# A change to a kernel

A Trainium2 kernel in Tile. Each change is traced through the code before it is run; then its result is given, and at the end why.

## The reference

~~~python
import math
import jax, jax.numpy as jnp
from jax import lax
import numpy as np
D_MODEL = 1024
BATCH = 1
SEQ = 1024
DEPTH = 2
CHUNK = 64
MEM_LEN = 256
N_MIXERS = 2
N_A = (DEPTH + 1) // 2
N_B = DEPTH // 2
D_LRU = D_MODEL // 2
LRU_BLOCKS = 8
LRU_BLK = D_LRU // LRU_BLOCKS
CONV_WIDTH = 4
LRU_C = 8.0
FOX_HEADS = 8
FOX_HD = 64
FOX_WIDTH = FOX_HEADS * FOX_HD
Q_BLOCK = 128
XA_HEADS = 4
XA_HD = 128
XA_WIDTH = XA_HEADS * XA_HD
D_FF = 4 * D_MODEL
EPS = 1e-6
NEG_INF = -1e30
kernel_name = "hybrid_rglru_fox_memxattn_trunk"
def rms_norm(x, g):
    xf = x.astype(jnp.float32)
    y = xf * lax.rsqrt(jnp.mean(xf * xf, axis=-1, keepdims=True) + EPS)
    return (y * g.astype(jnp.float32)).astype(x.dtype)
def _lin_combine(left, right):
    a1, b1 = left
    a2, b2 = right
    return a1 * a2, a2 * b1 + b2
def rglru_group(h, w_in, conv_w, conv_b, w_r, b_r, w_i, b_i, lam):
    B, S, _ = h.shape
    proj = h @ w_in
    u, gate, xq = jnp.split(proj, [D_LRU, 2 * D_LRU], axis=-1)
    u = lax.conv_general_dilated(
        u, conv_w[:, None, :].astype(u.dtype), window_strides=(1,),
        padding=[(CONV_WIDTH - 1, 0)], dimension_numbers=("NWC", "WIO", "NWC"),
        feature_group_count=D_LRU) + conv_b
    ub = u.reshape(B, S, LRU_BLOCKS, LRU_BLK)
    r = jax.nn.sigmoid(jnp.einsum("bsnc,ncd->bsnd", ub, w_r).reshape(B, S, D_LRU) + b_r)
    i = jax.nn.sigmoid(jnp.einsum("bsnc,ncd->bsnd", ub, w_i).reshape(B, S, D_LRU) + b_i)
    log_a = -LRU_C * r.astype(jnp.float32) * jax.nn.softplus(-lam.astype(jnp.float32))
    a = jnp.exp(log_a)
    b = jnp.sqrt(-jnp.expm1(2.0 * log_a)) * (i.astype(jnp.float32) * u.astype(jnp.float32))
    _, hs = lax.associative_scan(_lin_combine, (a, b), axis=1)
    y = hs.astype(h.dtype) * jax.nn.gelu(gate, approximate=True)
    return y, xq
def fox_group(h, w_in, b_f, q_gain, k_gain):
    B, S, _ = h.shape
    n_qb = S // Q_BLOCK
    proj = h @ w_in
    q, k, v, f_logit, xq = jnp.split(
        proj, [FOX_WIDTH, 2 * FOX_WIDTH, 3 * FOX_WIDTH, 3 * FOX_WIDTH + FOX_HEADS], axis=-1)
    q = rms_norm(q.reshape(B, S, FOX_HEADS, FOX_HD), q_gain)
    k = rms_norm(k.reshape(B, S, FOX_HEADS, FOX_HD), k_gain)
    v = v.reshape(B, S, FOX_HEADS, FOX_HD)
    log_f = jax.nn.log_sigmoid(f_logit.astype(jnp.float32) + b_f.astype(jnp.float32))
    c = jnp.cumsum(log_f, axis=1).transpose(0, 2, 1)
    kh = k.transpose(0, 2, 1, 3)
    vh = v.transpose(0, 2, 1, 3)
    q_blocks = q.reshape(B, n_qb, Q_BLOCK, FOX_HEADS, FOX_HD).transpose(1, 0, 3, 2, 4)
    c_blocks = c.reshape(B, FOX_HEADS, n_qb, Q_BLOCK).transpose(2, 0, 1, 3)
    q_pos = jnp.arange(S, dtype=jnp.int32).reshape(n_qb, Q_BLOCK)
    k_pos = jnp.arange(S, dtype=jnp.int32)
    scale = 1.0 / math.sqrt(FOX_HD)
    def one_block(args):
        qb, cb, pos = args
        s = jnp.einsum("bhqd,bhkd->bhqk", qb, kh).astype(jnp.float32) * scale
        s = s + cb[..., :, None] - c[:, :, None, :]
        s = jnp.where(pos[:, None] >= k_pos[None, :], s, NEG_INF)
        p = jax.nn.softmax(s, axis=-1)
        return jnp.einsum("bhqk,bhkd->bhqd", p.astype(vh.dtype), vh)
    o = lax.map(one_block, (q_blocks, c_blocks, q_pos))
    o = o.transpose(1, 0, 3, 2, 4).reshape(B, S, FOX_WIDTH)
    return o, xq
def memory_group(xq, mem, g_mem, w_kv, q_gain, k_gain):
    B, S, _ = xq.shape
    M = mem.shape[1]
    kv = rms_norm(mem, g_mem) @ w_kv
    k, v = jnp.split(kv, [XA_WIDTH], axis=-1)
    q = rms_norm(xq.reshape(B, S, XA_HEADS, XA_HD), q_gain)
    k = rms_norm(k.reshape(B, M, XA_HEADS, XA_HD), k_gain)
    v = v.reshape(B, M, XA_HEADS, XA_HD)
    s = jnp.einsum("bshd,bmhd->bhsm", q, k).astype(jnp.float32) * (1.0 / math.sqrt(XA_HD))
    p = jax.nn.softmax(s, axis=-1)
    o = jnp.einsum("bhsm,bmhd->bshd", p.astype(v.dtype), v)
    return o.reshape(B, S, XA_WIDTH)
def sqrelu_mlp(h, w1, w2):
    return jnp.square(jax.nn.relu(h @ w1)) @ w2
def setup_inputs(seed: int = 0) -> dict:
    key = jax.random.key(seed)
    ks = jax.random.split(key, 32)
    f32 = jnp.float32
    def nrm(k, shape, fan_in):
        return jax.random.normal(k, shape, f32) * (fan_in ** -0.5)
    def gain(k, shape):
        return 1.0 + 0.05 * jax.random.normal(k, shape, f32)
    def small(k, shape):
        return 0.02 * jax.random.normal(k, shape, f32)
    x = jax.random.normal(ks[0], (BATCH, SEQ, D_MODEL), f32)
    mem = jax.random.normal(ks[1], (BATCH, MEM_LEN, D_MODEL), f32)
    a_c = jax.random.uniform(ks[2], (N_A, D_LRU), f32, 0.9, 0.999)
    s_lam = a_c ** (1.0 / LRU_C)
    lru_lambda = jnp.log(s_lam) - jnp.log1p(-s_lam)
    return {
        "x": x,
        "mem": mem,
        "norm_mix": gain(ks[3], (DEPTH, D_MODEL)),
        "norm_mem": gain(ks[4], (DEPTH, D_MODEL)),
        "w_mem_kv": nrm(ks[5], (DEPTH, D_MODEL, 2 * XA_WIDTH), D_MODEL),
        "xa_q_gain": gain(ks[6], (DEPTH, XA_HD)),
        "xa_k_gain": gain(ks[7], (DEPTH, XA_HD)),
        "w_out": nrm(ks[8], (DEPTH, D_LRU + XA_WIDTH, D_MODEL), D_LRU + XA_WIDTH),
        "norm_mlp": gain(ks[9], (DEPTH, D_MODEL)),
        "w_mlp_in": nrm(ks[10], (DEPTH, D_MODEL, D_FF), D_MODEL),
        "w_mlp_out": nrm(ks[11], (DEPTH, D_FF, D_MODEL), D_FF),
        "w_in_a": nrm(ks[12], (N_A, D_MODEL, 2 * D_LRU + XA_WIDTH), D_MODEL),
        "conv_w": nrm(ks[13], (N_A, CONV_WIDTH, D_LRU), CONV_WIDTH),
        "conv_b": small(ks[14], (N_A, D_LRU)),
        "w_rgate": nrm(ks[15], (N_A, LRU_BLOCKS, LRU_BLK, LRU_BLK), LRU_BLK),
        "b_rgate": small(ks[16], (N_A, D_LRU)),
        "w_igate": nrm(ks[17], (N_A, LRU_BLOCKS, LRU_BLK, LRU_BLK), LRU_BLK),
        "b_igate": small(ks[18], (N_A, D_LRU)),
        "lru_lambda": lru_lambda,
        "w_in_b": nrm(ks[19], (N_B, D_MODEL, 3 * FOX_WIDTH + FOX_HEADS + XA_WIDTH), D_MODEL),
        "b_forget": jax.random.uniform(ks[20], (N_B, FOX_HEADS), f32, 1.0, 6.0),
        "fox_q_gain": gain(ks[21], (N_B, FOX_HD)),
        "fox_k_gain": gain(ks[22], (N_B, FOX_HD)),
    }
def reference(x, mem, norm_mix, norm_mem, w_mem_kv, xa_q_gain, xa_k_gain, w_out,
              norm_mlp, w_mlp_in, w_mlp_out, w_in_a, conv_w, conv_b, w_rgate, b_rgate,
              w_igate, b_igate, lru_lambda, w_in_b, b_forget, fox_q_gain, fox_k_gain):
    for layer in range(DEPTH):
        h = rms_norm(x, norm_mix[layer])
        j = layer // N_MIXERS
        if layer % N_MIXERS == 0:
            y_mix, xq = rglru_group(h, w_in_a[j], conv_w[j], conv_b[j], w_rgate[j], b_rgate[j],
                                    w_igate[j], b_igate[j], lru_lambda[j])
        else:
            y_mix, xq = fox_group(h, w_in_b[j], b_forget[j], fox_q_gain[j], fox_k_gain[j])
        y_mem = memory_group(xq, mem, norm_mem[layer], w_mem_kv[layer],
                             xa_q_gain[layer], xa_k_gain[layer])
        x = x + jnp.concatenate([y_mix, y_mem], axis=-1) @ w_out[layer]
        x = x + sqrelu_mlp(rms_norm(x, norm_mlp[layer]), w_mlp_in[layer], w_mlp_out[layer])
    return x
_drawn_inputs = setup_inputs
def setup_inputs(seed=0):
    import zlib
    import numpy as np
    out = dict(_drawn_inputs(seed))
    spreads = {}
    factors = {'norm_mem': 8.0,
     'xa_q_gain': 8.0,
     'xa_k_gain': 8.0,
     'b_rgate': 34.062,
     'b_igate': 29.835,
     'fox_q_gain': 22.446,
     'fox_k_gain': 22.699}
    for name, (base, spread) in spreads.items():
        noise = np.random.default_rng([zlib.crc32(name.encode()), seed]).standard_normal(out[name].shape)
        drawn = base * np.exp(spread * noise) if base else spread * noise
        out[name] = __import__('jax').numpy.asarray(drawn.astype(out[name].dtype))
    for name, factor in factors.items():
        out[name] = (out[name] * factor).astype(out[name].dtype)
    return out
~~~

## The kernel

This version passes the check below. Parts that the changes do not touch are left out, as marked.

~~~python
import math
from collections import deque
from contextlib import ExitStack
import concourse.bass as bass
import concourse.tile as tile
from concourse import mybir
from concourse.masks import make_identity
from concourse._compat import with_exitstack
F32 = mybir.dt.float32
F32R = mybir.dt.float32r
I32 = mybir.dt.int32
AF = mybir.ActivationFunctionType
ALU = mybir.AluOpType
AX = mybir.AxisListType
PSUM = bass.MemoryType.PSUM
DRAM = bass.MemoryType.DRAM
P = 128
S = 1024
D = 1024
H = 512
KD = 8
M = 256
DFF = 4096
EPS = 1e-6
# ... lines 25 to 27 left out
MAGIC = 12582912.0
BIG = 3.0e38
GELU_C = math.sqrt(2.0 / math.pi)
PCOLS = {}
def _layout():
    n = 0
    for name, w in (
        ("gmix0", 8), ("gmix1", 8), ("gmem0", 8), ("gmem1", 8), ("gmlp0", 8), ("gmlp1", 8),
        ("xq0", 1), ("xq1", 1), ("xk0", 1), ("xk1", 1), ("conv", 16), ("convb", 4),
        ("br", 4), ("bi", 4), ("lam", 4), ("fq", 1), ("fk", 1), ("bf", 8),
    ):
        PCOLS[name] = (n, w)
        n += w
    return n
NPAR = _layout()
class Slots:
    def __init__(self, tiles):
        self.free_ = deque(tiles)
        self.low = len(tiles)
    def get(self):
        t = self.free_.popleft()
        self.low = min(self.low, len(self.free_))
        return t
    def put(self, *ts):
        for t in ts:
            self.free_.append(t)
def drain(g):
    for _ in g:
        pass
def advance(g, n=1):
    live = True
    for _ in range(n):
        if next(g, StopIteration) is StopIteration:
            live = False
            break
    return live
def weave(main, side, rate):
    acc = 0.0
    for _ in main:
        acc += rate
        k = int(acc)
        acc -= k
        advance(side, k)
def chain(*gs):
    for g in gs:
        yield from g
PRM = {
    "nz": 4,
    "xorder": 0,
    "in_a0": 0.3, "xq0": 0.7, "in_u1": 1.0,
    "in_g1": 1.0, "xq1": 1.0, "op0": 1.0, "op1": 0.3,
    "fp00": 1.0, "mid": 1.2, "fp10": 0.8, "fp11": 1.0, "opx": 0.8, "opl": 0.5,
    "cp_xa0": 0, "cp_xa1": 0, "cp_xb0": 0, "cp_xb1": 0, "cp_f00": 0, "cp_f01": 0, "cp_f10": 0, "cp_f11": 0,
    "cp_kv0": 0, "cp_kv1": 0,
    "pa": (1, 3), "pb0": (), "pb1": (), "pb2": (), "pm0": (), "pm1": (),
}
class Builder:
    NR = 58
    NF = 25
    FW = 515
    PB = {"pj": 2, "s": 2, "pt": 3, "o": 1}
    def __init__(self, ctx, tc, ins, out):
        self.tc, self.nc, self.ins, self.out = tc, tc.nc, ins, out
        nc = self.nc
        cst = ctx.enter_context(tc.tile_pool(name="cst", bufs=1))
        self.sm = ctx.enter_context(tc.tile_pool(name="sm", bufs=2))
        self.ps = ctx.enter_context(tc.tile_pool(name="ps", bufs=1, space=PSUM))
        self.dr = ctx.enter_context(tc.tile_pool(name="dr", bufs=1, space=DRAM))
        self.cst = cst
        self.R = Slots([cst.tile([P, 512], F32R, name=f"r{i}") for i in range(self.NR)])
        self.F = Slots([cst.tile([P, self.FW], F32, name=f"f{i}") for i in range(self.NF)])
        self.wraw = [cst.tile([P, 1056], F32, name=f"wr{i}") for i in range(2)]
        self.whi = [cst.tile([P, 1056], F32R, name=f"wh{i}") for i in range(3)]
        self.wlo = [cst.tile([P, 1056], F32R, name=f"wl{i}") for i in range(3)]
        self.par = cst.tile([P, NPAR], F32, name="par")
        nc.sync.dma_start(self.par, ins["par"])
        self.ident = cst.tile([P, P], F32, name="ident")
        make_identity(nc, self.ident)
        self.ones = cst.tile([P, P], F32, name="ones")
        nc.vector.memset(self.ones, 1.0)
        self.cD = cst.tile([P, 1], F32, name="cD")
        nc.vector.memset(self.cD, 1.0 / D)
        self.grp = None
        self.grp_prev, self.grp_cur = [], []
        self.plan = []
        self.wpos = self.wload = self.wrawn = 0
        self.rs_tok = [None, None]
# ... lines 115 to 117 left out
        self.uid = 0
        self.pool_parts = PRM["pa"]
        self.done = set()
        self.hid = {}
# ... lines 122 to 127 left out
    def nm(self, s):
        self.uid += 1
        return f"{s}_{self.uid}"
    def pc(self, name, i=0, n=1):
        a = PCOLS[name][0] + i
        return self.par[:, a:a + n]
    def psum(self, tag):
        return self.ps.tile([P, 512], F32, tag=tag, bufs=self.PB[tag], name=self.nm("ps" + tag))
    def small(self, n, tag, bufs=2):
        return self.sm.tile([P, n], F32, tag=tag, bufs=bufs, name=self.nm(tag))
    def after(self, later, earlier):
        self.tc.add_manual_dep(
            later.ins, earlier.ins.name,
            mybir.DependencyInfo(mybir.DependencyClass.NoSync, mybir.DependencyReason.DATA),
            reason="order")
    def tab(self, grp, *a, **k):
        i = self.nc.scalar.activation(*a, **k)
        if grp != self.grp:
            self.grp = grp
            self.grp_prev, self.grp_cur = self.grp_cur, []
            for p in self.grp_prev:
                self.after(i, p)
        else:
            self.after(i, self.grp_cur[0])
        self.grp_cur.append(i)
        return i
    def _wbuf(self, i, bufs):
        return bufs[i % len(bufs)][:, :self.plan[i][1]]
    def _wraw(self, upto):
        while self.wrawn < min(len(self.plan), upto):
            i = self.wrawn
            self.nc.sync.dma_start(self._wbuf(i, self.wraw), self.plan[i][0])
            self.wrawn += 1
    def _wsplit(self, upto):
        nc = self.nc
        while self.wload < min(len(self.plan), upto):
            i = self.wload
            self._wraw(i + 1)
            n = self.plan[i][1]
            parts = self.plan[i][2]
            raw, hi, lo = (self._wbuf(i, b) for b in (self.wraw, self.whi, self.wlo))
            for q in range(parts):
                s = slice(q * n // parts, (q + 1) * n // parts)
                nc.scalar.activation(hi[:, s], raw[:, s], AF.Copy)
                eng = nc.gpsimd if q in self.pool_parts else nc.vector
                eng.tensor_tensor(lo[:, s], raw[:, s], hi[:, s].bitcast(F32), ALU.subtract)
            self.wload += 1
            self._wraw(self.wload + 2)
    def wnext(self):
        i = self.wpos
        self.wpos += 1
        self._wsplit(i + 3)
        return self._wbuf(i, self.whi), self._wbuf(i, self.wlo)
    def wpair(self):
        i = self.wpos
        self.wpos += 2
        self._wsplit(i + 3)
        return [(self._wbuf(j, self.whi), self._wbuf(j, self.wlo)) for j in (i, i + 1)]
    def mm(self, out, terms):
        n = len(terms)
        for j, (a, b) in enumerate(terms):
            self.nc.tensor.matmul(out, lhsT=a, rhs=b, start=(j == 0), stop=(j == n - 1))
    def mmq(self, out, terms, q):
        n = len(terms)
        for j, (a, b) in enumerate(terms):
            self.nc.tensor.matmul(out, lhsT=a, rhs=b, start=(j == 0), stop=(j == n - 1))
            if (j + 1) % q == 0 and j + 1 < n:
                yield
    @staticmethod
    def t3(ah, al, bh, bl):
        return [(ah, bh), (ah, bl), (al, bh)]
    def rsqrt(self, v, n, tag):
        nc = self.nc
        y = self.small(n, tag)
        t = self.small(n, tag + "t")
        nc.vector.tensor_scalar(y.bitcast(I32), v.bitcast(I32), -0.5, float(0x5F3759DF), ALU.mult, ALU.add)
        for _ in range(3):
            nc.vector.tensor_tensor(t, y, y, ALU.mult)
            nc.vector.scalar_tensor_tensor(t, t, -0.5, v, ALU.mult, ALU.mult)
            nc.vector.scalar_tensor_tensor(y, t, 1.5, y, ALU.add, ALU.mult)
        return y
    def log1p_exp_negabs(self, z, n, tag):
        nc = self.nc
        V = nc.vector
# ... lines 212 to 237 left out
    def sqacc(self, k, h, xt, eng=None):
        nc = self.nc
        sq = self.F.get()
        nc.scalar.activation(sq[:, :H], xt, AF.Square)
        if k == 0:
            self.ss[h] = sq
        else:
            (eng or nc.gpsimd).tensor_tensor(self.ss[h][:, :H], self.ss[h][:, :H], sq[:, :H], ALU.add)
            self.F.put(sq)
    def split(self, xt, g, n=H):
        hi, lo = self.R.get(), self.R.get()
        self.nc.scalar.activation(hi[:, :n], xt, AF.Copy, scale=g)
        self.nc.vector.scalar_tensor_tensor(lo[:, :n], xt, g, hi[:, :n].bitcast(F32), ALU.mult, ALU.subtract)
        return hi, lo
    def split_sb(self, src, n=H):
        hi, lo = self.R.get(), self.R.get()
        self.nc.scalar.activation(hi[:, :n], src, AF.Copy)
        self.nc.vector.tensor_tensor(lo[:, :n], src, hi[:, :n].bitcast(F32), ALU.subtract)
        return hi, lo
    def norm_fin(self, h, bcast):
        drain(self.norm_fin_g(h, bcast))
    def norm_fin_g(self, h, bcast):
        nc = self.nc
        ss = self.ss[h]
        st = self.psum("o")
        for t in range(4):
            self.mm(st[:, t:t + 1], [(ss[:, t * P:(t + 1) * P], self.cD)])
        self.vx[h] = self.small(4, f"vx{h}")
        nc.vector.tensor_scalar(self.vx[h], st[:, :4], EPS, None, ALU.add)
        self.rs_tok[h] = self.rsqrt(self.vx[h], 4, f"rst{h}")
        self.F.put(ss)
        if bcast:
            yield
            dg = self.F.get()
            for t in range(4):
                nc.vector.tensor_scalar(dg[:, t * P:(t + 1) * P], self.ident, self.rs_tok[h][:, t:t + 1], None, ALU.mult)
            pb = self.psum("o")
            self.mm(pb, [(self.ones, dg[:, :H])])
            self.rsb[h] = dg
            nc.scalar.activation(dg[:, :H], pb, AF.Copy)
    def load_x(self, k, h, src):
        x = self.F.get()
        self.nc.sync.dma_start(x[:, :H], src[k, :, h * H:(h + 1) * H])
        return x
    def norm_split(self, h, g, src, stats):
        xs = self.xg[h] = []
        for k in range(8):
            x = self.load_x(k, h, src)
            if stats:
                self.sqacc(k, h, x[:, :H])
            xs.append(self.split(x[:, :H], self.pc(g, k)))
            self.F.put(x)
            yield
    def xg_free(self, h):
        for hi, lo in self.xg[h]:
            self.R.put(hi, lo)
    def tok_proj(self, xs, t, ws, n):
        ps = self.psum("pj")
        c = slice(t * P, (t + 1) * P)
        terms = []
        for k in range(8):
            wh, wl = ws[k // 4]
            s = slice((k % 4) * n, (k % 4 + 1) * n)
            terms += self.t3(xs[k][0][:, c], xs[k][1][:, c], wh[:, s], wl[:, s])
        yield from self.mmq(ps[:, :n], terms, 12)
        return ps
    def raw_stats(self, ps, raw, st, hd, dve):
        nc = self.nc
        if dve:
            nc.vector.tensor_copy(raw, ps[:, :M])
        else:
            nc.scalar.activation(raw, ps[:, :M], AF.Copy)
        sq = self.F.get()
        nc.scalar.activation(sq[:, :M], raw, AF.Square)
        nc.vector.reduce_sum(st, sq[:, :M].rearrange("p (a b) -> p a b", b=hd), AX.X)
        self.F.put(sq)
    def plan_kv(self, l, idx=range(8)):
        for c in idx:
            self.plan.append((self.ins["wkv"][l * 8 + c], 1024, 4))
    def kv(self, l):
        nc = self.nc
# ... lines 319 to 324 left out
        for i in range(4):
            a, b = self.R.get(), self.R.get()
            rel += [a, b]
            for j in range(2):
# ... lines 329 to 332 left out
                xs.append((a[:, s], b[:, s]))
            sq = ss if i == 0 else self.F.get()
            nc.scalar.activation(sq[:, :H], raw[i][:, :H], AF.Square)
            if i:
                nc.gpsimd.tensor_tensor(ss[:, :H], ss[:, :H], sq[:, :H], ALU.add)
                self.F.put(sq)
        self.F.put(*raw)
# ... lines 340 to 345 left out
        for c in range(2):
            ws = self.wpair()
            for t in range(2):
                ps = yield from self.tok_proj(xs, t, ws, M)
                self.raw_stats(ps, kn[t][:, c * M:(c + 1) * M], kst[:, t * 4 + c * 2:t * 4 + c * 2 + 2], P, PRM[f"cp_kv{l}"])
                yield
        st = self.psum("o")
# ... lines 353 to 364 left out
        for t in range(2):
            v3 = kn[t][:, :H].rearrange("p (a b) -> p a b", b=P)
            nc.vector.tensor_tensor(v3, v3, rk[:, t * 4:(t + 1) * 4].unsqueeze(2).broadcast_to([P, 4, P]), ALU.mult)
        self.vM = [(self.R.get(), self.R.get()) for _ in range(2)]
        for c in range(2):
# ... lines 370 to 383 left out
            kt = self.R.get()
            nc.scalar.activation(kt[:, :M], pt[:, :M], AF.Copy, scale=gkq)
            nc.vector.scalar_tensor_tensor(kt[:, M:], pt[:, :M], gkq, kt[:, :M].bitcast(F32), ALU.mult, ALU.subtract)
            self.kT.append(kt)
        self.F.put(*kn)
    def kv_free(self):
        self.R.put(*self.kT)
        for a, b in self.vM:
            self.R.put(a, b)
    def xq_proj(self, h, l=0):
        nc = self.nc
        raw = [self.F.get() for _ in range(4)]
        st = self.small(16, "xst", 1)
        for c in range(2):
            ws = self.wpair()
            for t in range(4):
                ps = yield from self.tok_proj(self.xg[h], t, ws, M)
                self.raw_stats(ps, raw[t][:, c * M:(c + 1) * M], st[:, t * 4 + c * 2:t * 4 + c * 2 + 2], P, PRM[f"cp_x{'ab'[l]}{h}"])
                yield
        ve = self.small(4, "fve", 1)
        nc.vector.tensor_scalar(ve, self.vx[h], EPS, None, ALU.mult)
        for t in range(4):
            s4 = st[:, t * 4:(t + 1) * 4]
            nc.vector.tensor_scalar(s4, s4, 1.0 / 128, ve[:, t:t + 1], ALU.mult, ALU.add)
        r = self.rsqrt(st, 16, "xr")
        for t in range(4):
            v3 = raw[t][:, :H].rearrange("p (a b) -> p a b", b=P)
            nc.gpsimd.tensor_tensor(v3, v3, r[:, t * 4:(t + 1) * 4].unsqueeze(2).broadcast_to([P, 4, P]), ALU.mult)
        self.xraw = raw
    def xattn(self, h):
        nc = self.nc
        raw = self.xraw
        xqs = []
        for hd in range(4):
            pt = self.psum("pt")
            for t in range(4):
                nc.tensor.transpose(pt[:, t * P:(t + 1) * P], raw[t][:, hd * P:(hd + 1) * P], self.ident)
            xqs.append(self.split_sb(pt))
            yield
        self.F.put(*raw)
        pts = [[], []]
        def scores(pr):
            for t in range(4):
                sp = self.psum("s")
                for j in range(2):
                    qh, ql = xqs[2 * pr + j]
                    kt = self.kT[2 * pr + j]
                    c = slice(t * P, (t + 1) * P)
                    self.mm(sp[:, j * M:(j + 1) * M], self.t3(qh[:, c], ql[:, c], kt[:, :M], kt[:, M:]))
                nb = self.small(2, "xnb")
                nc.vector.reduce_max(nb, sp.rearrange("p (a b) -> p a b", b=M), AX.X)
                nc.vector.tensor_scalar(nb, nb, -1.0, None, ALU.mult)
                p = self.F.get()
                sm = self.small(2, "xsm")
                for j in range(2):
# ... lines 439 to 442 left out
                for j in range(2):
                    nc.gpsimd.tensor_scalar(p[:, j * M:(j + 1) * M], p[:, j * M:(j + 1) * M], rc[:, j:j + 1], 0.0, ALU.mult, ALU.add)
                pts[pr].append(p)
                yield
# ... lines 447 to 449 left out
        def values(pr):
            pend = None
            o = None
            def pv(hd, mt, ph, pl, o):
                vh, vl = self.vM[mt]
                c = slice(hd * P, (hd + 1) * P)
                for q, (a, b) in enumerate(self.t3(vh[:, c], vl[:, c], ph, pl)):
                    nc.tensor.matmul(o, lhsT=a, rhs=b, start=(mt == 0 and q == 0), stop=(mt == 1 and q == 2))
                self.R.put(ph, pl)
                if mt == 1:
                    ys.append(self.split_sb(o))
            for j in range(2):
                hd = 2 * pr + j
                for mt in range(2):
# ... lines 464 to 466 left out
                    ph, pl = self.split_sb(pt)
                    if pend is not None:
                        pv(*pend)
                    if mt == 0:
# ... lines 471 to 477 left out
        a, b = scores(1), values(0)
        live = True
        while live:
            x1, x2 = advance(a), advance(b)
            live = x1 or x2
            yield
        yield from values(1)
    def plan_st(self, name, idx):
        for i in idx:
            self.plan.append((self.ins[name][i], 1024, 1))
    def plan_mv(self, name, idx=range(4)):
        for i in idx:
            self.plan.append((self.ins[name][i], 1024, 4))
    def proj_T(self, xs, tag="pj"):
        wh, wl = self.wnext()
        ps = self.psum(tag)
        terms = []
        for k in range(8):
            c = slice(k * P, (k + 1) * P)
            terms += self.t3(wh[:, c], wl[:, c], xs[k][0], xs[k][1])
        yield from self.mmq(ps, terms, 6)
        return ps
    def lru_init(self):
        nc = self.nc
        self.halo = [self.cst.tile([P, 3], F32, name=f"halo{m}") for m in range(4)]
        self.hsl = [self.cst.tile([P, 1], F32, name=f"hsl{m}") for m in range(4)]
        for m in range(4):
            nc.vector.memset(self.halo[m], 0.0)
    def lru_setup(self):
        nc = self.nc
        lam = self.pc("lam", 0, 4)
        L = self.log1p_exp_negabs(lam, 4, "spl")
# ... lines 510 to 512 left out
        self.sp4 = self.cst.tile([P, 4], F32, name="sp4")
        self.sp8 = self.cst.tile([P, 4], F32, name="sp8")
# ... lines 515 to 549 left out
    def lru_gate(self, h, m, ps):
        nc = self.nc
        g, t = self.F.get(), self.F.get()
        G, T = g[:, :H], t[:, :H]
        nc.vector.tensor_tensor(G, ps, self.rsb[h][:, :H], ALU.mult)
        nc.scalar.activation(T, G, AF.Square)
        nc.gpsimd.tensor_scalar(T, T, 0.044715, 1.0, ALU.mult, ALU.add)
        nc.gpsimd.tensor_tensor(T, T, G, ALU.mult)
        self.tab("e", T, T, AF.Tanh, scale=GELU_C)
        nc.vector.scalar_tensor_tensor(G, T, 1.0, G, ALU.add, ALU.mult)
        self.F.put(t)
        return g
    def lru_scan(self, h, ri):
        nc = self.nc
        V = nc.vector
# ... lines 565 to 574 left out
        for m in range(4):
# ... lines 576 to 580 left out
            V.tensor_scalar(t[:, n], t[:, n], -1.0, 2.0, ALU.mult, ALU.add)
            nc.gpsimd.tensor_tensor(r0[:, n], r0[:, n], t[:, n], ALU.mult)
            self.F.put(t)
            self.tab("q", r[:, n], r[:, n], AF.Sqrt, scale=4.0)
            yield
        ys = []
        for m in range(4):
            r, i = ri[m]
            inv = r0s[m]
            nc.gpsimd.tensor_tensor(r[:, n], r[:, n], inv[:, n], ALU.mult)
            V.tensor_tensor(i[:, n], i[:, n], r[:, n], ALU.mult)
            V.tensor_scalar(inv[:, n], inv[:, n], 2.0, -1.0, ALU.mult, ALU.add)
            V.tensor_tensor_scan(r[:, n], inv[:, n], i[:, n], 0.0 if h == 0 else self.hsl[m], ALU.mult, ALU.add)
            if h == 0:
                V.tensor_copy(self.hsl[m], r[:, 511:512])
# ... lines 596 to 599 left out
    def lru_out(self, h, gts):
        self.ymix[h] = []
        n = slice(0, H)
        for g, r in zip(gts, self.hs[h]):
            self.nc.vector.scalar_tensor_tensor(g[:, n], g[:, n], 0.5, r[:, n], ALU.mult, ALU.mult)
            self.ymix[h].append(self.split_sb(g[:, n]))
            self.F.put(g, r)
            yield
    def outproj(self, h, ks, src, dst, gain, last):
        nc = self.nc
        if last and gain is not None:
            self.xg[h] = []
            self.x[h] = []
        for m in range(8):
# ... lines 614 to 617 left out
            for i, k in enumerate(ks):
                c = slice(i * P, (i + 1) * P)
                terms += self.t3(wh[:, c], wl[:, c], *(self.ymix[h][k] if k < 4 else self.ymem[h][k - 4]))
            yield from self.mmq(ps, terms, 6)
            xv = x[:, :H]
            nc.vector.tensor_tensor(xv, xv, ps, ALU.add)
            if last:
                self.sqacc(m, h, xv, None if gain is None else nc.vector)
            if dst is not None:
                nc.sync.dma_start(dst[m, :, h * H:(h + 1) * H], xv)
            if last and gain is not None:
                self.xg[h].append(self.split(xv, self.pc(gain, m)))
                self.x[h].append(x)
            else:
                self.F.put(x)
            yield
        for k in ks:
            self.R.put(*(self.ymix[h][k] if k < 4 else self.ymem[h][k - 4]))
    def outproj2(self, h, k0, k1, src, gain, side):
        nc = self.nc
# ... lines 638 to 640 left out
        def terms(ks, ws):
            t = []
            for i, k in enumerate(ks):
                c = slice(i * P, (i + 1) * P)
                t += self.t3(ws[0][:, c], ws[1][:, c], *(self.ymix[h][k] if k < 4 else self.ymem[h][k - 4]))
            return t
        def part(ps, ks, first, last):
            ts = terms(ks, self.wnext())
            for j, (a, b) in enumerate(ts):
                nc.tensor.matmul(ps, lhsT=a, rhs=b, start=(first and j == 0), stop=(last and j == len(ts) - 1))
                if j == 5:
                    yield
        for m in range(n):
            pss.append(self.psum(tags[m]))
            yield from part(pss[m], k0, True, False)
            advance(side, 2)
            yield
        drain(side)
        self.xg[h] = []
        self.x[h] = []
        for m in range(8):
            x = self.load_x(m, h, src)
            if m == n:
                pss.append(self.psum("pj"))
                yield from part(pss[m], k0, True, False)
            yield from part(pss[m], k1, False, True)
            xv = x[:, :H]
            nc.vector.tensor_tensor(xv, xv, pss[m], ALU.add)
            self.sqacc(m, h, xv, nc.vector)
            self.xg[h].append(self.split(xv, self.pc(gain, m)))
            self.x[h].append(x)
            yield
        for k in k0 + k1:
            self.R.put(*(self.ymix[h][k] if k < 4 else self.ymem[h][k - 4]))
    def kv_gw_free(self):
        self.kv_free()
        for a, b in self.gw:
            self.R.put(a, b)
        yield
    def plan_mlp(self, l):
        w1 = [(self.ins["w1"][l * 32 + m], 1024, 1) for m in range(32)]
        w2 = [(self.ins["w2"][l * 32 + i], 1024, 1) for i in range(32)]
        self.plan += w1[0:4]
        for g in range(8):
            self.plan += w1[4 * (g + 1):4 * (g + 1) + 2]
            self.plan += w2[4 * g:4 * g + 4]
            self.plan += w1[4 * (g + 1) + 2:4 * (g + 2)]
    def mlp_z(self, m, hs, hook=None):
        nc = self.nc
        wh, wl = self.wnext()
        for h in hs:
            xs = self.xg[h]
            ps = self.psum("pj")
            terms = []
            for k in range(8):
                c = slice(k * P, (k + 1) * P)
                terms += self.t3(wh[:, c], wl[:, c], xs[k][0], xs[k][1])
            yield from self.mmq(ps, terms, 6)
            if hook is not None and h == 1:
                hook()
            r = self.F.get()
            n = slice(0, H)
            nc.vector.scalar_tensor_tensor(r[:, n], ps, 0.0, self.rsb[h][:, n], ALU.max, ALU.mult)
            hi, lo = self.R.get(), self.R.get()
            nc.scalar.activation(hi, r[:, n], AF.Square)
            nc.gpsimd.tensor_tensor(r[:, n], r[:, n], r[:, n], ALU.mult)
            nc.vector.tensor_tensor(lo, r[:, n], hi.bitcast(F32), ALU.subtract)
            self.F.put(r)
            self.hid[(m, h)] = (hi, lo)
            yield
    def mlp_early(self, nz):
        for m in range(nz):
            yield from self.mlp_z(m, (0,))
    def mlp(self, l, src, nz, nxt=None):
        nc = self.nc
        hid = self.hid
        for m in range(4):
            drain(self.mlp_z(m, (1,) if m < nz else (0, 1), (lambda: self.norm_fin(1, True)) if m == 0 else None))
        self.x[0] = [self.load_x(k, 0, src) for k in range(8)]
        for g in range(8):
            if g < 7:
                for m in range(4 * g + 4, 4 * g + 6):
                    drain(self.mlp_z(m, (0, 1)))
            else:
                for h in range(2):
                    self.xg_free(h)
                    self.F.put(self.rsb[h])
                if l == 0:
                    advance(nxt)
                    self.xg[0] = []
            for c in range(4):
                wh, wl = self.wnext()
                for d in range(2):
                    dm = 2 * c + d
                    for h in range(2):
                        ps = self.psum("pj")
                        terms = []
                        for kk in range(4):
                            s = slice(kk * M + d * P, kk * M + (d + 1) * P)
                            terms += self.t3(wh[:, s], wl[:, s], *hid[(4 * g + kk, h)])
                        self.mm(ps, terms)
                        x = self.x[h][dm][:, :H]
                        nc.vector.tensor_tensor(x, x, ps, ALU.add)
                        if g == 7:
                            if l == 0:
                                nc.sync.dma_start(self.xs[dm, :, h * H:(h + 1) * H], x)
                                self.sqacc(dm, h, x, nc.vector if h == 0 else None)
                                if h == 0:
                                    self.xg[0].append(self.split(x, self.pc("gmix1", dm)))
                            else:
                                nc.sync.dma_start(self.out[dm, :, h * H:(h + 1) * H], x)
                            self.F.put(self.x[h][dm])
            for m in range(4 * g, 4 * g + 4):
                for h in range(2):
                    self.R.put(*hid[(m, h)])
            if g < 7:
                for m in range(4 * g + 6, 4 * g + 8):
                    drain(self.mlp_z(m, (0, 1)))
    def fox_setup(self):
        nc = self.nc
        self.tri = self.cst.tile([P, P], F32, name="tri")
        nc.gpsimd.memset(self.tri, 1.0)
        nc.gpsimd.affine_select(out=self.tri, in_=self.tri, pattern=[[1, P]], base=0,
                                channel_multiplier=-1, compare_op=ALU.is_ge, fill=0.0)
        self.idr = self.cst.tile([P, P], F32R, name="idr")
        nc.scalar.activation(self.idr, self.ident, AF.Copy)
        self.msk = self.cst.tile([P, P], F32R, name="msk")
        t = self.F.get()
        nc.gpsimd.memset(t[:, :P], 0.0)
        nc.gpsimd.affine_select(out=t[:, :P], in_=t[:, :P], pattern=[[-1, P]], base=0,
                                channel_multiplier=1, compare_op=ALU.is_ge, fill=1.0e30)
        nc.scalar.activation(self.msk, t[:, :P], AF.Copy)
        self.F.put(t)
        self.gk8 = self.cst.tile([P, 1], F32, name="gk8")
        nc.vector.tensor_scalar(self.gk8, self.pc("fk"), -0.125, None, ALU.mult)
        self.cs = self.dr.tile([2, 32, P], F32, name="cscr")
        self.kscr = self.dr.tile([2, 8, 2, 64, H], F32, name="kscr")
        self.qscr = self.dr.tile([2, 8, 2, 64, H], F32, name="qscr")
        self.yscr = self.dr.tile([4, P, H], F32, name="yscr")
        self.carry = None
    def plan_fox(self, c):
        for w in ("wkb", "wqb"):
            self.plan_mv(w, (2 * c, 2 * c + 1))
        for kk in range(2):
            self.plan.append((self.ins[f"wvb{c}"][kk], 1024 if c else 1056, 4))
    def fox_proj(self, h, c):
        nc = self.nc
        xs = self.xg[h]
        rs = self.rs_tok[h]
        raw = [self.F.get() for _ in range(4)]
        st = self.small(32, "fst", 1)
        for w in range(2):
            ws = self.wpair()
            for t in range(4):
                ps = yield from self.tok_proj(xs, t, ws, M)
                self.raw_stats(ps, raw[t][:, w * M:(w + 1) * M], st[:, t * 8 + w * 4:t * 8 + w * 4 + 4], 64, PRM[f"cp_f{h}{c}"])
                yield
        ve = self.small(4, "fve", 1)
        nc.vector.tensor_scalar(ve, self.vx[h], EPS, None, ALU.mult)
        for t in range(4):
            s8 = st[:, t * 8:(t + 1) * 8]
            nc.vector.tensor_scalar(s8, s8, 1.0 / 64, ve[:, t:t + 1], ALU.mult, ALU.add)
        r = self.rsqrt(st, 32, "fr")
        for t in range(4):
            v3 = raw[t][:, :H].rearrange("p (a b) -> p a b", b=64)
            nc.vector.tensor_tensor(v3, v3, r[:, t * 8:(t + 1) * 8].unsqueeze(2).broadcast_to([P, 8, 64]), ALU.mult)
        def trans(i):
            pt = self.psum("pt")
            for t in range(4):
                nc.tensor.transpose(pt[:, t * P:(t + 1) * P], raw[t][:, i * P:(i + 1) * P], self.ident)
            hi, lo = self.split(pt, self.gk8 if i < 2 else self.pc("fq"))
            scr = self.kscr if i < 2 else self.qscr
            hd = 4 * c + 2 * (i % 2)
            for j, x in enumerate((hi, lo)):
                nc.sync.dma_start(scr[h, hd:hd + 2, j], x.bitcast(F32))
            self.R.put(hi, lo)
        if c == 0:
            fl = self.small(32, "fl", 1)
            fl3 = fl.rearrange("p (a t) -> p a t", t=4)
        ws = self.wpair()
        n = 256 if c else 264
        for t in range(4):
            ps = yield from self.tok_proj(xs, t, ws, n)
            v = self.R.get()
            v4 = v.rearrange("p (a b) -> p a b", b=P)
            src = ps[:, :M].rearrange("p (a b) -> p a b", b=64)
            nc.scalar.activation(v4[:, :, 0:64], src, AF.Copy, scale=rs[:, t:t + 1])
            nc.vector.scalar_tensor_tensor(v4[:, :, 64:128], src, rs[:, t:t + 1],
                                           v4[:, :, 0:64].bitcast(F32), ALU.mult, ALU.subtract)
            self.vst[(4 * h + t, c)] = v
            if c == 0:
                nc.vector.scalar_tensor_tensor(fl3[:, :, t], ps[:, 256:264], rs[:, t:t + 1],
                                               self.pc("bf", 0, 8), ALU.mult, ALU.add)
# ... lines 834 to 839 left out
    def fox_decay(self, h, fl):
        nc = self.nc
        L = self.log1p_exp_negabs(fl, 32, "lf")
# ... lines 843 to 852 left out
        if h == 0:
            nc.vector.memset(pre3[:, :, 0], 0.0)
        else:
            nc.vector.tensor_copy(pre3[:, :, 0], self.carry)
        for t in range(4):
# ... lines 858 to 865 left out
        ct = self.sm.tile([32, P], F32, tag="ct", bufs=1, name=self.nm("ct"))
# ... lines 867 to 869 left out
    def fox_load(self, h, hd):
        nc = self.nc
        qs = []
        for j in range(2):
            q = self.R.get()
            nc.gpsimd.dma_start(q, self.qscr[h, hd, j:j + 1].broadcast_to([2, 64, H]))
            qs.append(q)
        ks = []
        for b in range(h + 1):
            k = self.R.get()
            nc.gpsimd.dma_start(k, self.kscr[b, hd].rearrange("a p t -> (a p) t"))
            ks.append(k)
        return qs, ks
    def fox_ck(self, h, hd):
        ck = []
        for b in range(h + 1):
            c = self.F.get()
            self.nc.sync.dma_start(c[:, :H], self.cs[b, hd * 4:(hd + 1) * 4].rearrange("a b -> (a b)").unsqueeze(0).broadcast_to([P, H]))
            ck.append(c)
        return ck
    def fox_scores(self, h, hd, qk, ps):
# ... lines 891 to 893 left out
        for i in range(4):
            row, mn = [], None
            for b in range(h + 1):
                n = H if b < h else (i + 1) * P
                sp = self.psum("s")
                c = slice(i * P, (i + 1) * P)
                for a, q in enumerate(qs):
                    nc.tensor.matmul(sp[:, :n], lhsT=q[:, c], rhs=ks[b][:, :n], start=(a == 0), stop=(a == 1 and b < h))
                if b == h:
                    nc.tensor.matmul(sp[:, i * P:n], lhsT=self.idr, rhs=self.msk, start=False, stop=True)
                s = self.F.get()
                m2 = self.small(1, f"mn{b}", 3)
                nc.vector.tensor_tensor_reduce(s[:, :n], sp[:, :n], ck[b][:, :n], 1.0,
                                               BIG if mn is None else mn, ALU.add, ALU.min, accum_out=m2)
                mn = m2
                row.append((s, n))
# ... lines 910 to 916 left out
            for s, n in row:
                nc.gpsimd.tensor_scalar(s[:, :n], s[:, :n], rc, 0.0, ALU.mult, ALU.add)
            ps.append([s for s, _ in row])
            yield
        self.R.put(*qs, *ks)
        self.F.put(*ck)
    def fox_pv(self, h, hd, ps):
# ... lines 924 to 926 left out
        def pv(j, c, ph, pl):
            v = self.vst[(j, hd // 4)][:, (hd % 4) * P:(hd % 4 + 1) * P]
            nc.tensor.matmul(o[:, c], lhsT=v, rhs=ph[:, c], start=(j == 0), stop=False)
            nc.tensor.matmul(o[:, c], lhsT=v, rhs=pl[:, c], start=False, stop=(j == nj - 1))
            self.R.put(ph, pl)
        pend = None
        for j in range(nj):
            b, jj = j // 4, j % 4
            lo_i = jj if b == h else 0
            pt = self.psum("pt")
            for i in range(lo_i, 4):
# ... lines 938 to 942 left out
            if jj == 3:
                self.F.put(*[row[b] for row in ps])
            if pend is not None:
                pv(*pend)
            pend = (j, c, ph, pl)
# ... lines 948 to 951 left out
        n = slice(0, H)
        a, b = (slice(0, 64), slice(64, 128)) if hd % 2 == 0 else (slice(64, 128), slice(0, 64))
        nc.scalar.activation(self.osum[a, n], o[b, :], AF.Copy)
        nc.vector.tensor_tensor(self.osum[a, n], self.osum[a, n], o[a, :], ALU.add)
        if hd % 2:
            if h == 0:
                nc.sync.dma_start(self.yscr[hd // 2], self.osum[:, n])
            else:
                self.ymix[h].append(self.split_sb(self.osum[:, n]))
            self.F.put(self.osum)
        yield
    def fox(self, h):
# ... lines 964 to 966 left out
        for hd in range(9):
            while hd < 8 and (h, hd // 4) not in self.done:
                yield
            if hd < 8:
                ps = []
                if qk is None:
                    qk = self.fox_load(h, hd)
                sc = self.fox_scores(h, hd, qk, ps)
                qk = None
            else:
                sc = iter(())
            pv = self.fox_pv(h, hd - 1, pend) if hd else iter(())
            live = True
            rows = 0
            while live:
                live = advance(sc)
                rows += 1
                for _ in range(1 + h):
                    live = advance(pv) or live
                yield
            pend = ps
    def run(self):
        self.xs = self.dr.tile([8, P, S], F32, name="xspill")
        nc = self.nc
        xT = self.ins["xT"]
        K_M, K_X, K_0, K_1 = [4, 5, 6, 7], [0, 1, 2, 3], [0, 1], [2, 3]
        self.plan_st("wina", range(4))
        for m in range(4):
            self.plan_kv(0, (2 * m, 2 * m + 1))
            self.plan_st("wina", (4 + m,))
        self.plan_mv("wxqa")
        self.plan_mv("wxqa")
        self.plan_st("wina", range(8))
        self.plan_st("wout0", range(8))
        w0 = self.ins["wout0"]
        self.plan += [(w0[m, :, 0:512], 512, 1) for m in range(7)]
        self.plan += [(w0[m, :, 512:1024], 512, 1) for m in range(7)]
        self.plan += [(w0[7, :, 0:512], 512, 1), (w0[7, :, 512:1024], 512, 1)]
        self.plan_mlp(0)
        self.plan_kv(1)
        self.plan_mv("wxqb")
        self.plan_fox(0)
        self.plan_fox(1)
        self.plan += [(self.ins["wout1m"][m], 512, 1) for m in range(8)]
        self.plan_mv("wxqb")
        self.plan_fox(0)
        self.plan_fox(1)
        self.plan += [(self.ins["wout1x"][m], 512, 1) for m in range(8)]
        self.plan += [(self.ins["wout1m"][m], 512, 1) for m in range(8)]
        self.plan += [(self.ins["w1"][32 + m], 1024, 1) for m in range(PRM["nz"])]
        self.plan += [(self.ins["wout1x"][m], 512, 1) for m in range(8)]
        self.plan_mlp(1)
        self._wraw(1)
        nrm = [self.norm_split(h, "gmix0", xT, True) for h in range(2)]
        advance(nrm[0], 4)
        self._wraw(2)
        drain(nrm[0])
        kv = self.kv(0)
        gts = [[], []]
        ris = [{}, {}]
        def in_a0():
            ucs = {}
            h = 0
            nf = self.norm_fin_g(h, True)
            ps = []
            self.lru_init()
            for m in range(4):
                ps.append((yield from self.proj_T(self.xg[h], "pj" if m < 2 else "s")))
                if m < 2:
                    advance(nf)
                    yield
                if m == 1:
                    for j in range(2):
                        ucs[j] = self.lru_u(h, j, ps[j])
                    self.lru_setup()
                    advance(kv)
                elif m > 1:
                    ucs[m] = self.lru_u(h, m, ps[m])
                    yield
            for m in range(3):
                ris[h][m] = self.lru_gates(h, m, ucs[m])
            for m in range(4):
                for _ in range(4):
                    advance(kv)
                    yield
                ps = yield from self.proj_T(self.xg[h])
# ... lines 1053 to 1056 left out
            self.F.put(self.rsb[h])
            drain(kv)
        ucs1 = {}
        def in_u1():
            for m in range(4):
                ps = yield from self.proj_T(self.xg[1])
                ucs1[m] = self.lru_u(1, m, ps)
                yield
        def in_g1():
            for m in range(4):
                ps = yield from self.proj_T(self.xg[1])
                gts[1].append(self.lru_gate(1, m, ps))
                yield
            self.F.put(self.rsb[1])
        side = nrm[1]
        weave(in_a0(), side, PRM["in_a0"])
        drain(side)
        lru0 = chain(self.lru_scan(0, ris[0]), self.lru_out(0, gts[0]))
        weave(self.xq_proj(0), lru0, PRM["xq0"])
        drain(lru0)
        self.xg_free(0)
        self.norm_fin(1, True)
        xa0 = self.xattn(0)
        weave(self.xq_proj(1), xa0, PRM["xq1"])
        weave(in_u1(), xa0, PRM["in_u1"])
        drain(xa0)
        for m in range(4):
            ris[1][m] = self.lru_gates(1, m, ucs1[m])
        side = [self.xattn(1), self.lru_scan(1, ris[1])]
        side = chain(*side[::-1 if PRM["xorder"] else 1])
        weave(in_g1(), side, PRM["in_g1"])
        self.xg_free(1)
        side = chain(side, self.lru_out(1, gts[1]))
        weave(self.outproj(0, K_M + K_X, xT, self.xs, None, True), side, PRM["op0"])
        side = chain(side, self.kv_gw_free())
        ns = self.norm_split(0, "gmlp0", self.xs, False)
        self.norm_fin(0, True)
        weave(self.outproj2(1, K_M, K_X, xT, "gmlp0", side), ns, PRM["op1"])
        drain(ns)
        kv = self.kv(1)
        self.pool_parts = PRM["pm0"]
        self.mlp(0, self.xs, 0, kv)
        self.fox_setup()
        self.norm_fin(0, False)
        drain(kv)
        self.vst = {}
        drain(self.xq_proj(0, 1))
        self.norm_fin(1, False)
        xa = self.xattn(0)
        self.pool_parts = PRM["pb0"]
        weave(self.fox_proj(0, 0), xa, PRM["fp00"])
        drain(xa)
        fx = self.fox(0)
        opm = self.outproj(0, K_M, self.xs, self.xs, None, False)
        drain(self.fox_proj(0, 1))
        self.xg_free(0)
        weave(chain(opm, self.norm_split(1, "gmix1", self.xs, False), self.xq_proj(1, 1)), fx, PRM["mid"])
        drain(fx)
        xa = self.xattn(1)
        self.pool_parts = PRM["pb1"]
# ... lines 1117 to 1128 left out
        def early():
            yield from self.outproj(0, K_X, self.xs, self.xs, None, True)
            self.norm_fin(0, True)
            ns = self.norm_split(0, "gmlp1", self.xs, False)
            op = self.outproj(1, K_M, self.xs, self.xs, None, False)
            for k, _ in enumerate(op):
                if k % 4 == 3:
                    advance(ns)
                yield
            drain(ns)
            yield from self.mlp_early(NZ)
        NZ = PRM["nz"]
# ... lines 1141 to 1148 left out
def kernel_body(ctx: ExitStack, tc: tile.TileContext, ins, out):
    Builder(ctx, tc, ins, out).run()
def _pack(inp):
    import numpy as np
    f = {k: np.ascontiguousarray(np.asarray(v)) for k, v in inp.items()}
    C = np.ascontiguousarray
    def st(w):
        k, n = w.shape
        return C(w.reshape(k // P, P, n // P, P).transpose(2, 1, 0, 3).reshape(n // P, P, k))
    def mv(w, width=256, kc=4):
        k, n = w.shape
        return C(w.reshape(k // (P * kc), kc, P, n // width, width).transpose(3, 0, 2, 1, 4)
                 .reshape(-1, P, kc * width))
# ... lines 1162 to 1173 left out
    w0, w1 = (f["w_out"][l].reshape(8, P, D) for l in range(2))
# ... lines 1175 to 1191 left out
    def put(name, a):
        s, w = PCOLS[name]
        par[:, s:s + w] = a
    def cols(v):
        return v.reshape(-1, P).T
# ... lines 1197 to 1207 left out
    put("fq", np.tile(f["fox_q_gain"][0], 2)[:, None])
    put("fk", np.tile(f["fox_k_gain"][0], 2)[:, None])
# ... lines 1210 to 1212 left out
def kernel(**inputs):
# ... lines 1214 to 1219 left out
    for name, a in arrays.items():
        feed[f"in_{name}_dram"] = a
        args[name] = nc.dram_tensor(f"in_{name}_dram", a.shape, mybir.dt.from_np(a.dtype), kind="ExternalInput").ap()
    out = nc.dram_tensor("out_0_dram", (8, P, S), F32, kind="ExternalOutput").ap()
# ... lines 1224 to 1229 left out
~~~

## The check

Each version is built for the chip and then run in the instruction-level simulator with its race detector on. The run must end, and the outputs must be finite and agree with the reference within bounds. A version can fail by a data race, a semaphore race, a deadlock, NaN or inf, wrong values, a read of memory that it has not written, or a refusal by the build. The simulator fills memory that was never written with NaN and refuses most reads of bytes that still belong to an earlier tile. Tile gives a tile its slot at its first write; tiles of one tag take their slots in the order in which the code first writes them, while other ready work may be reordered; a deadlock over slots is found when the kernel is built.

## Change 1, to the kernel above

~~~diff
--- before.py
+++ after.py
@@ -71,7 +71,12 @@
 def chain(*gs):
     for g in gs:
         yield from g
+CHOICE = {f"v3_{a}{b}": range(5) for a in range(2) for b in range(2)}
+CHOICE.update({f"x3_{a}{b}": range(5) for a in "ab" for b in range(2)})
+CHOICE["nz"] = range(5)
 PRM = {
+    "v3_00": 0, "v3_01": 0, "v3_10": 0, "v3_11": 0,
+    "x3_a0": 4, "x3_a1": 4, "x3_b0": 4, "x3_b1": 4,
     "nz": 4,
     "xorder": 0,
     "in_a0": 0.3, "xq0": 0.7, "in_u1": 1.0,
@@ -408,7 +413,7 @@
         r = self.rsqrt(st, 16, "xr")
         for t in range(4):
             v3 = raw[t][:, :H].rearrange("p (a b) -> p a b", b=P)
-            nc.gpsimd.tensor_tensor(v3, v3, r[:, t * 4:(t + 1) * 4].unsqueeze(2).broadcast_to([P, 4, P]), ALU.mult)
+            (nc.gpsimd if t < PRM[f"x3_{'ab'[l]}{h}"] else nc.vector).tensor_tensor(v3, v3, r[:, t * 4:(t + 1) * 4].unsqueeze(2).broadcast_to([P, 4, P]), ALU.mult)
         self.xraw = raw
     def xattn(self, h):
         nc = self.nc
@@ -677,10 +682,10 @@
         for a, b in self.gw:
             self.R.put(a, b)
         yield
-    def plan_mlp(self, l):
+    def plan_mlp(self, l, nz):
         w1 = [(self.ins["w1"][l * 32 + m], 1024, 1) for m in range(32)]
         w2 = [(self.ins["w2"][l * 32 + i], 1024, 1) for i in range(32)]
-        self.plan += w1[0:4]
+        self.plan += w1[nz:4] + (w1[0:4] if nz else [])
         for g in range(8):
             self.plan += w1[4 * (g + 1):4 * (g + 1) + 2]
             self.plan += w2[4 * g:4 * g + 4]
@@ -696,7 +701,7 @@
                 c = slice(k * P, (k + 1) * P)
                 terms += self.t3(wh[:, c], wl[:, c], xs[k][0], xs[k][1])
             yield from self.mmq(ps, terms, 6)
-            if hook is not None and h == 1:
+            if hook is not None:
                 hook()
             r = self.F.get()
             n = slice(0, H)
@@ -714,8 +719,16 @@
     def mlp(self, l, src, nz, nxt=None):
         nc = self.nc
         hid = self.hid
-        for m in range(4):
-            drain(self.mlp_z(m, (1,) if m < nz else (0, 1), (lambda: self.norm_fin(1, True)) if m == 0 else None))
+        nf = self.norm_fin_g(1, True)
+        step = lambda: advance(nf)
+        if nz:
+            for m in range(nz, 4):
+                drain(self.mlp_z(m, (0,), step))
+            for m in range(4):
+                drain(self.mlp_z(m, (1,), lambda: drain(nf)))
+        else:
+            for m in range(4):
+                drain(self.mlp_z(m, (0, 1), step))
         self.x[0] = [self.load_x(k, 0, src) for k in range(8)]
         for g in range(8):
             if g < 7:
@@ -803,7 +816,7 @@
         r = self.rsqrt(st, 32, "fr")
         for t in range(4):
             v3 = raw[t][:, :H].rearrange("p (a b) -> p a b", b=64)
-            nc.vector.tensor_tensor(v3, v3, r[:, t * 8:(t + 1) * 8].unsqueeze(2).broadcast_to([P, 8, 64]), ALU.mult)
+            (nc.gpsimd if t < PRM[f"v3_{h}{c}"] else nc.vector).tensor_tensor(v3, v3, r[:, t * 8:(t + 1) * 8].unsqueeze(2).broadcast_to([P, 8, 64]), ALU.mult)
         def trans(i):
             pt = self.psum("pt")
             for t in range(4):
@@ -1002,7 +1015,7 @@
         self.plan += [(w0[m, :, 0:512], 512, 1) for m in range(7)]
         self.plan += [(w0[m, :, 512:1024], 512, 1) for m in range(7)]
         self.plan += [(w0[7, :, 0:512], 512, 1), (w0[7, :, 512:1024], 512, 1)]
-        self.plan_mlp(0)
+        self.plan_mlp(0, 0)
         self.plan_kv(1)
         self.plan_mv("wxqb")
         self.plan_fox(0)
@@ -1015,7 +1028,7 @@
         self.plan += [(self.ins["wout1m"][m], 512, 1) for m in range(8)]
         self.plan += [(self.ins["w1"][32 + m], 1024, 1) for m in range(PRM["nz"])]
         self.plan += [(self.ins["wout1x"][m], 512, 1) for m in range(8)]
-        self.plan_mlp(1)
+        self.plan_mlp(1, PRM["nz"])
         self._wraw(1)
         nrm = [self.norm_split(h, "gmix0", xT, True) for h in range(2)]
         advance(nrm[0], 4)
~~~

### Trace

1. The hunks, in order.
- H1: adds `CHOICE` (unused in the printed code) and the keys `v3_*` = 0, `x3_*` = 4.
- H2: in `xq_proj`, the engine of the `v3 * r` multiply is now chosen by `x3_*`. Touches F tiles `raw[t]` and small tag "xr".
- H3: `plan_mlp(l, nz)`; the first weight entries become `w1[nz:4] + (w1[0:4] if nz else [])`. Touches `wraw` (2 buffers), `whi` and `wlo` (3 each).
- H4: `mlp_z` calls `hook()` for every h, not only h == 1.
- H5: the first loop of `mlp` drives `norm_fin_g(1, True)` by steps. Touches PSUM tags "o" (1 buf) and "pj" (2 bufs), `ss[1]`, tags `vx1`, `rst1`, the F queue and `rsb[1]`.
- H6: in `fox_proj`, the engine of the multiply is chosen by `v3_*`.
- H7, H8: `plan_mlp(0, 0)` and `plan_mlp(1, PRM["nz"])`.

2. H1, H2, H6. Does an engine change? In `xq_proj`, t runs 0..3 and `t < 4` always holds, so gpsimd is chosen; both operands are SBUF. The keys formed are x3_a0, x3_a1 (l=0) and x3_b0, x3_b1 (l=1), all defined. In `fox_proj`, `t < 0` never holds, so vector is chosen; keys v3_00 to v3_11 are defined for h, c in 0..1. The emitted instructions are the old ones.

3. H3, H7, H8. Does the weight plan still match the `wnext()` calls?
- Layer 0, nz=0: the plan is `w1[0:4] + []`. The new else-branch calls `mlp_z(m, (0, 1), step)` for m = 0..3, one `wnext()` each. Four entries, four calls, m in order.
- Layer 1, nz=4: the plan is `w1[4:4] + w1[0:4]`, four entries. `range(4, 4)` is empty, then `mlp_z(m, (1,), ...)` runs for m = 0..3, four calls.
- The early entries `w1[32 + m]` are untouched, and `mlp_early(NZ)` consumes them.
- The layer-1 `mlp` call is in the part of `run` left out. `NZ = PRM["nz"]` stands just before it. Whatever value it passes, 4 gives four calls, and the plan list is identical to the old one.

4. H4, H5, layer 0 (`self.mlp(0, self.xs, 0, kv)`). The generator `nf` is lazy and has one `yield`, after `self.F.put(ss)`. By hand:
- m=0, h=0: 24 matmuls into a "pj" tile; `step` runs the first half: `st = self.psum("o")`, four matmuls, `vx[1]`, `rs_tok[1]`, `F.put(ss)`. Then `r` reads `ps` and `self.rsb[0]`.
- m=0, h=1: 24 matmuls into the other "pj" slot; `step` runs the second half: `dg`, `pb`, `self.rsb[h] = dg`, the Copy. Then `r` reads `self.rsb[1]`.
- m=1..3: `next(g, StopIteration)` on a finished generator returns the default, and `advance` emits nothing.

5. Are the inputs of the moved first half written? `ss[1]` is completed by `self.sqacc(m, h, xv, nc.vector)` for m = 0..7 in `outproj2(1, ...)`. `weave` runs its main generator to the end before `mlp` starts. `self.kv(1)` is only created there, and first advanced at g == 7. All eight squares are therefore traced ahead of the read.

6. Is `rsb` valid at each read? `rsb[0]` comes from `self.norm_fin(0, True)` ahead of the `outproj2` weave and is released only at g == 7. `rsb[1]` held a layer-0 tile that `in_g1` released, so a read before reassignment would be stale. The first read with h=1 is the `scalar_tensor_tensor` line, placed after `hook()`, and the second step at m=0, h=1 reassigns and writes `dg` first. The stale tile is never read.

7. The F queue in layer 0. Old order: get r, put r, put ss, get dg, get r. New order: put ss, get r, put r, get dg, get r. The put comes earlier, so the number of free tiles at each get is equal or higher, and `popleft` cannot newly fail. Could `r` be the tile `ss`? If the queue were short, yes; these are persistent `cst` tiles, and Tile orders the vector write to `r` after the four matmuls that read `ss`. The next reader of `ss[1]` follows a `sqacc(0, 1, ...)` that rebinds it. From here the queue holds the same tiles, two of them swapped in position. Each printed user writes the range it reads before reading it; `lru_u`, which is left out, has finished by then.

8. PSUM tag "o" with one slot. Could the earlier `st` wait on a live tile? The `tags` list of `outproj2` is left out and may include "o". Every `pss[m]` is last read by `tensor_tensor(xv, xv, pss[m], ALU.add)` inside `outproj2`, traced before `mlp`. `st` is read by `tensor_scalar(self.vx[h], st[:, :4], ...)` at once, and `pb` is first written later. The chain is st matmuls, vector read, release, pb matmul, and none of it waits on a "pj" tile.

9. A cycle between "pj" and the inserted work? On the vector engine the traced order is now: `vx`, ten `rsqrt` instructions, the read of pj(h=0), the `lo` subtract, four `dg` writes, the read of pj(h=1). The read of pj(h=1) needs the scalar Copy of `pb`, which needs the pb matmul, which needs `dg`. The m=1 matmuls need pj slot 0, freed by the h=0 read, which depends only on earlier-traced work. Each dependency points backward in trace order.

10. Accumulation bits. The `st` matmuls with `start=True` are traced after `mmq` has emitted all 24 terms, and they write a different tile. The Trainium skill, "PSUM — Partial Sum Buffer", states that a first matmul clears bits only in the bank holding its output. Live PSUM tiles are padded to a bank each, so the "pj" groups keep their bits even when the scheduler interleaves them. Each column of `st` is a single-matmul group, and clearing bits leaves the data.

11. Small tags `vx1`, `rst1`, `rst1t` (2 bufs). They are allocated the same number of times. The earlier `vx[1]` was last read in `xq_proj(1)`, well before `mlp`, so the earlier allocation finds a free slot.

12. Layer 1, nz=4. At m=0 the hook is `drain(nf)`, run after the matmuls and before the read of `rsb[1]`, at the point where `norm_fin(1, True)` ran. For m=1..3 `drain` iterates over a finished generator. `mlp_early` passes no hook, so `hook is not None` is false. The trace is unchanged.

13. Weighing. No fault was found. The only altered emission is the first half of `norm_fin_g(1, True)` moving ahead by one projection in layer 0. The riskiest access is the read of `self.rsb[1]` at m=0, h=1, closed by `hook()` running the second half, with `self.rsb[h] = dg`, just before it. The residual risk lies in unseen lines that meet a permuted F queue. The version should pass.

Verdict before the run: it passes the check (chance of passing: 93 in 100).

### Result

The version passed the check.

## Why change 1 passed

A near version gave wrong values:

~~~text
output 0 (1, 1024, 1024): relative error 5.242e+04 (under 2e-2 is asked for); farthest at (0, 786, 684): -11911451.0 for 5.478987693786621
~~~

From that version to this one:

~~~diff
--- before.py
+++ after.py
@@ -726,5 +726,5 @@
                 drain(self.mlp_z(m, (0,), step))
             for m in range(4):
-                drain(self.mlp_z(m, (1,), step))
+                drain(self.mlp_z(m, (1,), lambda: drain(nf)))
         else:
             for m in range(4):
~~~

The weak place is the first read of `self.rsb[1]` in `mlp_z`, the line `scalar_tensor_tensor(r[:, n], ps, 0.0, self.rsb[h][:, n], ...)`. The rule comes from the code: `norm_fin_g(1, True)` has one `yield`, and `self.rsb[h] = dg` stands after it, so both halves must be traced before the first read with h = 1.

With nz = 0 the hook fires at h = 0 and again at h = 1, so two `step` calls suffice. With nz = 4, `range(nz, 4)` is empty and the first hook call is already at h = 1. There `lambda: drain(nf)` runs both halves at once.

The near version passes `step` in that place. At m = 0 it traces only the first half, so `rsb[1]` still names the layer-0 tile, given back by `self.F.put(self.rsb[h])` at g == 7. The `Slots` tiles are persistent `cst` tiles, so Tile orders the read and the bytes count as written, but they likely hold another user's data. The 128 hidden units of m = 0 are scaled by it and then squared, which fits a finite -11911451.0. The farthest element, token 786, lies in half h = 1 (tokens 512 to 1023). The layer-1 `mlp` call is not printed; the message fits nz = 4.

On a chip. No chip run of this version is shown, and a pass in the simulator leaves that open.

The trace in hindsight. Steps 6 and 12 decided it: `hook()` reassigns `rsb[1]` before its first read, by two `step` calls in layer 0 and by `drain(nf)` in layer 1. Step 3 is right that the plan list is identical to the old one, since `plan_mlp(1, PRM["nz"])` is printed and gets 4. Its "Whatever value it passes" is too wide: with 1 to 3 passed to `mlp`, the first loops would make 8 − nz `wnext()` calls against four entries. Steps 3 and 12 rested on the left-out layer-1 `mlp` call, step 8 on the left-out `tags` list, and step 7 on unseen users of the F queue. The result settles, for the simulator, the doubt about the permuted queue and the single "o" slot.

To carry over. When a normalisation generator is advanced by hooks instead of drained, count the hook calls that precede the first read of its result in every branch, including one whose first loop is empty. With a hand-kept free list of persistent tiles, a missed step can read a released tile and show only as wrong values.
